# A change to a kernel

A Trainium2 kernel in Tile. Each change is traced through the code before it is run; then its result is given, and at the end why.

## The inputs

From the reference program:

~~~python
D_MODEL = 1024
BATCH = 1
SEQ = 512
DEPTH = 2
HEAD_DIM = 64
SWA_Q_HEADS = 8
SWA_KV_HEADS = 2
WINDOW = 128
BLOCK = 128
DIFF_HEADS = 4
DIFF_QK_DIM = 64
DIFF_V_DIM = 2 * DIFF_QK_DIM
D_FF = ((8 * D_MODEL // 3 + 127) // 128) * 128
CONV_WIDTH = 3
ROPE_THETA = 10000.0
EPS = 1e-6
NEG = -1e30
SWA_Q = SWA_Q_HEADS * HEAD_DIM
SWA_KV = SWA_KV_HEADS * HEAD_DIM
DIFF_Q = DIFF_HEADS * 2 * DIFF_QK_DIM
DIFF_V = DIFF_HEADS * DIFF_V_DIM
IN_COLS = SWA_Q + 2 * SWA_KV + 2 * DIFF_Q + DIFF_V
MIX_WIDTH = SWA_Q + DIFF_V
kernel_name = "hybrid_swa_sink_diffattn_convglu"
_drawn_inputs = setup_inputs
def setup_inputs(seed: int = 0) -> dict:
    key = jax.random.key(seed)
    ks = jax.random.split(key, 20)
    f32 = jnp.float32
    nrm = lambda k, shp, sc: jax.random.normal(k, shp, f32) * sc
    L = DEPTH
    return {
        "x": nrm(ks[0], (BATCH, SEQ, D_MODEL), 1.0),
        "g_attn": 1.0 + nrm(ks[1], (L, D_MODEL), 0.02),
        "w_in": nrm(ks[2], (L, D_MODEL, IN_COLS), D_MODEL ** -0.5),
        "qn_a": 1.0 + nrm(ks[3], (L, HEAD_DIM), 0.02),
        "kn_a": 1.0 + nrm(ks[4], (L, HEAD_DIM), 0.02),
        "sink": nrm(ks[5], (L, SWA_Q_HEADS), 0.5),
        "qn_b": 1.0 + nrm(ks[6], (L, DIFF_QK_DIM), 0.02),
        "kn_b": 1.0 + nrm(ks[7], (L, DIFF_QK_DIM), 0.02),
        "lq1": nrm(ks[8], (L, DIFF_QK_DIM), 0.1),
        "lk1": nrm(ks[9], (L, DIFF_QK_DIM), 0.1),
        "lq2": nrm(ks[10], (L, DIFF_QK_DIM), 0.1),
        "lk2": nrm(ks[11], (L, DIFF_QK_DIM), 0.1),
        "subln": 1.0 + nrm(ks[12], (L, DIFF_V_DIM), 0.02),
        "w_out": nrm(ks[13], (L, MIX_WIDTH, D_MODEL), MIX_WIDTH ** -0.5),
        "g_ffn": 1.0 + nrm(ks[14], (L, D_MODEL), 0.02),
        "w_up": nrm(ks[15], (L, D_MODEL, 2 * D_FF), D_MODEL ** -0.5),
        "conv_w": nrm(ks[16], (L, CONV_WIDTH, D_FF), CONV_WIDTH ** -0.5),
        "conv_b": nrm(ks[17], (L, D_FF), 0.02),
        "w_down": nrm(ks[18], (L, D_FF, D_MODEL), D_FF ** -0.5),
    }
def setup_inputs(seed=0):
    import zlib
    import numpy as np
    out = dict(_drawn_inputs(seed))
    spreads = {}
    factors = {'qn_a': 8.0,
     'kn_a': 8.0,
     'sink': 8.0,
     'qn_b': 4.513,
     'kn_b': 4.176,
     'lq1': 4.022,
     'lk2': 3.483,
     'subln': 4.042,
     'g_ffn': 3.007,
     'conv_b': 4.45}
    for name, (base, spread) in spreads.items():
        noise = np.random.default_rng([zlib.crc32(name.encode()), seed]).standard_normal(out[name].shape)
        drawn = base * np.exp(spread * noise) if base else spread * noise
        out[name] = __import__('jax').numpy.asarray(drawn.astype(out[name].dtype))
    for name, factor in factors.items():
        out[name] = (out[name] * factor).astype(out[name].dtype)
    return out
~~~

## The kernel

This version passes the check below. Parts that the changes do not touch are left out, as marked.

~~~python
import math
from contextlib import ExitStack
import numpy as np
import concourse.bass as bass
import concourse.tile as tile
from concourse import mybir
from concourse._compat import with_exitstack
F32 = mybir.dt.float32
F32R = mybir.dt.float32r
AF = mybir.ActivationFunctionType
ALU = mybir.AluOpType
AX = mybir.AxisListType.X
P = 128
S = 512
D = 1024
NK = D // P
NT = S // P
DEPTH = 2
HD = 64
D_FF = 2816
NF = D_FF // P
EPS = 1e-6
NEG = -1e30
FF_PARTS = ((0, 12), (12, 22))
CHUNKS = ("akv", "aq0", "aq1", "bv0", "bq0", "bk0", "bv1", "bq1", "bk1")
CW = 256
ATT = 92.0
AHEAD = 3
LAG = 2
RP = 7
YP = 3
SMP = 12
EARLY_IN = 4
FIRST_SQ = 4
N_COL = NK + NK + 3 * NF + NF + 1
N_ROW = 4 * HD + 8 + 4 * HD
# ... lines 37 to 53 left out
):
    nc = tc.nc
    PSUM = bass.MemoryType.PSUM
    const = ctx.enter_context(tc.tile_pool(name="const", bufs=1))
    sb = ctx.enter_context(tc.tile_pool(name="sb", bufs=1))
    ps = ctx.enter_context(tc.tile_pool(name="ps", bufs=1, space=PSUM))
    def pair(name):
        return sb.tile([P, 2, S], F32R, tag="pair", bufs=8, name=name)
    def keep(name):
        return sb.tile([P, 2, S], F32R, tag="keep", bufs=10, name=name)
    def hid(name, part):
        return sb.tile([P, S], F32R, tag=f"hid{part}", bufs=NK, name=name)
    def prob(name):
        return sb.tile([P, S], F32R, tag="prob", bufs=6, name=name)
    def tmp(name, n=S):
        return sb.tile([P, n], F32, tag="tmp", bufs=7, name=name)
    def rp(name):
        return sb.tile([P, CW], F32, tag="rp", bufs=RP, name=name)
    def yp(name):
        return sb.tile([P, CW], F32, tag="yp", bufs=YP, name=name)
    def small(name, n):
        return sb.tile([P, n], F32, tag="small", bufs=28, name=name)
    def smp(name, n):
        return sb.tile([P, n], F32, tag="smp", bufs=SMP, name=name)
    def mm(name):
        return ps.tile([P, S], F32, tag="mm", bufs=2, name=name)
    def at(name):
        return ps.tile([P, S], F32, tag="at", bufs=4, name=name)
    def accum(name):
        return ps.tile([P, S], F32, tag="acc", bufs=1, name=name)
    def tq(name):
        return ps.tile([P, S], F32, tag="tq", bufs=1, name=name)
    cyc = {"i": 0}
    def wide(name):
        cyc["i"] += 1
        return (mm, at, at)[cyc["i"] % 3](name)
    def run(gen):
        for _ in gen:
            pass
    def chain(*gens):
        for g in gens:
            yield from g
    def weave(*tracks):
        live = [[g, total, 0.0, None] for g, total in tracks]
        while live:
            free = [v for v in live if v[3] is None or v[3]()]
            tr = min(free, key=lambda v: v[2] / v[1])
            try:
                step = next(tr[0])
                tr[3] = step if callable(step) else None
                if tr[3] is None:
                    tr[2] += step
            except StopIteration:
                live.remove(tr)
    x_sb = [const.tile([P, S], F32, name=f"x{k}") for k in range(NK)]
    x_v = xT.rearrange("(k p) s -> p k s", p=P)
    out_v = out.rearrange("(k p) s -> p k s", p=P)
    ident = const.tile([P, P], F32, name="ident")
    cols = const.tile([P, DEPTH, N_COL], F32, name="cols")
    rope_sb = const.tile([P, 2, NT, HD], F32, name="rope_sb")
    mask_sb = const.tile([P, 3 * P], F32, name="mask_sb")
    ones = const.tile([P, 1], F32, name="ones")
    nhalf = const.tile([P, 1], F32, name="nhalf")
# ... lines 117 to 132 left out
        for pi, (f0, f1) in enumerate(FF_PARTS):
# ... lines 134 to 141 left out
    def emit_unit():
        i = state["emitted"]
        src, (k, n), kind = units[i]
        raw = sb.tile([P, k, n], F32, tag="wr", bufs=2, name=f"wr{i}")
        hi = sb.tile([P, k, n], F32R, tag="wh", bufs=3, name=f"wh{i}")
        lo = sb.tile([P, k, n], F32R, tag="wl", bufs=3, name=f"wl{i}")
# ... lines 148 to 154 left out
    def next_unit():
        while state["emitted"] < min(len(units), state["used"] + 1 + AHEAD):
            emit_unit()
        u = ready[state["used"]]
        state["used"] += 1
        return u
    def mm3(acc, a, b, start, stop):
        nc.tensor.matmul(acc, lhsT=a[0], rhs=b[0], start=start, stop=False)
        nc.tensor.matmul(acc, lhsT=a[0], rhs=b[1], start=False, stop=False)
        nc.tensor.matmul(acc, lhsT=a[1], rhs=b[0], start=False, stop=stop)
    class Norm:
        def __init__(self, l, base, name):
            self.l, self.base, self.name = l, base, name
            self.first = l == 0 and base == 0
            self.x = []
            self.hi = [None] * NK
            self.lo = [None] * NK
            self.part = [sb.tile([P, S], F32, tag="sum", bufs=1, name=f"{name}_sum")]
        def add(self, k, x):
            g = cols[:, self.l, self.base + k:self.base + k + 1]
            self.hi[k] = hid(f"{self.name}_h{k}", 0)
            self.lo[k] = hid(f"{self.name}_l{k}", 1)
            nc.scalar.activation(self.hi[k], x, AF.Copy, scale=g)
            nc.vector.scalar_tensor_tensor(out=self.lo[k], in0=x, scalar=g, in1=self.hi[k],
                                           op0=ALU.mult, op1=ALU.subtract)
            self.x.append(x)
        def square(self, k):
            if self.first and k == FIRST_SQ:
                self.part.append(tmp(f"{self.name}_sum2"))
            sq = self.part[-1] if k == 0 or self.first and k == FIRST_SQ else tmp(f"{self.name}_q{k}")
            if self.first and k < FIRST_SQ:
                nc.gpsimd.tensor_tensor(out=sq, in0=self.x[k], in1=self.x[k], op=ALU.mult)
            else:
                nc.scalar.activation(sq, self.x[k], AF.Square)
            if sq is not self.part[-1]:
                eng = nc.vector if self.first and k >= FIRST_SQ else nc.gpsimd
                eng.tensor_tensor(out=self.part[-1], in0=self.part[-1], in1=sq, op=ALU.add)
# ... lines 192 to 203 left out
    def rsqrt(o, i):
        nc.gpsimd.tensor_tensor(out=o, in0=i, in1=nhalf.broadcast_to([P, i.shape[1]]), op=ALU.pow)
    def split_out(hi, lo, src):
        nc.scalar.copy(hi, src)
        nc.vector.tensor_tensor(out=lo, in0=src, in1=hi, op=ALU.subtract)
    warm = const.tile([P, 1], F32, name="warm")
    nc.scalar.activation(warm, ones, AF.Copy, scale=ones)
# ... lines 211 to 225 left out
    for l in range(depth):
        lam_init = 0.8 - 0.6 * math.exp(-0.3 * l)
        rows = sb.tile([P, N_ROW], F32, tag="rows", bufs=1, name=f"rows{l}")
        nc.sync.dma_start(rows, row_par[l:l + 1, :].partition_broadcast(P))
        tabs = [None] * 4
        def make_tabs(which):
            for i in which:
                tabs[i] = sb.tile([P, 2, NT, HD], F32, tag=f"tab{i}", bufs=1, name=f"tab{l}_{i}")
# ... lines 234 to 244 left out
        sink = rows[:, 256:264]
        nsink = sb.tile([P, 8], F32, tag="nsink", bufs=2, name=f"nsink{l}")
# ... lines 247 to 255 left out
        nlam = sb.tile([P, 1], F32, tag="nlam", bufs=2, name=f"nlam{l}")
# ... lines 257 to 261 left out
        h_in = norm
        def project(name, done, alloc):
            w = [next_unit(), next_unit()]
            for t in range(NT):
                bank = alloc(f"pj{l}_{name}_{t}")
                for k in range(NK):
                    mm3(bank[:, :CW],
                        (h_in.hi[k][:, t * P:(t + 1) * P], h_in.lo[k][:, t * P:(t + 1) * P]),
                        (w[k // 4][0][:, k % 4, :], w[k // 4][1][:, k % 4, :]), k == 0, k == NK - 1)
                    if k % 4 == 3:
                        if k == NK - 1:
                            done(bank, t)
                        yield 1.3
        def qk_out(bank, t, n, tab, dst, nm, rq):
            nh = n // HD
            nm = f"{nm}{l}_{t}"
            if n == P:
                raw = bank
            else:
                raw = rp(f"raw_{nm}")
                nc.scalar.activation(raw, bank[:, :n], AF.Copy, scale=r_tok[:, t:t + 1])
            sq = rp(f"sq_{nm}")[:, :n]
            nc.scalar.activation(sq, raw, AF.Square)
            ss = smp(f"ss_{nm}", nh)
            nc.vector.tensor_reduce(out=ss, in_=sq.rearrange("p (h d) -> p h d", d=HD), axis=AX, op=ALU.add)
            sv = smp(f"sv_{nm}", nh)
            rv = raw.rearrange("p (h d) -> p h d", d=HD)
            if rq is None:
                nc.vector.tensor_scalar(out=sv, in0=ss, scalar1=1.0 / HD, scalar2=EPS, op0=ALU.mult, op1=ALU.add)
                rs = smp(f"rs_{nm}", nh)
                rsqrt(rs, sv)
                nc.vector.tensor_tensor(out=rv, in0=rv, in1=rs.unsqueeze(2).broadcast_to([P, nh, HD]), op=ALU.mult)
            else:
                nc.vector.tensor_scalar(out=sv, in0=ss, scalar1=EPS * HD, scalar2=None, op0=ALU.add)
                rsqrt(rq, sv)
            tb = sq
            sv_ = tab[:, 1, t].rearrange("p (two d) -> p two d", two=2).unsqueeze(1).broadcast_to([P, nh, 2, 32])
            (nc.vector if nm[1] == "a" else nc.gpsimd).tensor_tensor(out=tb.rearrange("p (h two d) -> p h two d", two=2, d=32),
                                    in0=raw.rearrange("p (h two d) -> p h two d", two=2, d=32)[:, :, ::-1, :],
                                    in1=sv_, op=ALU.mult)
            cv = tab[:, 0, t].unsqueeze(1).broadcast_to([P, nh, HD])
            nc.gpsimd.tensor_tensor(out=rv, in0=rv, in1=cv, op=ALU.mult)
            nc.gpsimd.tensor_tensor(out=raw, in0=raw, in1=tb, op=ALU.add)
            tr = tq(f"tr_{nm}")
            nb = n // P
            for b in range(nb):
                nc.tensor.transpose(tr[:, b * P:(b + 1) * P], raw[:, b * P:(b + 1) * P], ident)
            split_out(dst[0][:, :, t * P:(t + 1) * P] if nb > 1 else dst[0][:, t * P:(t + 1) * P],
                      dst[1][:, :, t * P:(t + 1) * P] if nb > 1 else dst[1][:, t * P:(t + 1) * P],
                      tr[:, :n].rearrange("p (b q) -> p b q", q=P) if nb > 1 else tr[:, :n])
        def v_out(src, hi, lo, t):
            nc.scalar.activation(hi, src, AF.Copy, scale=r_tok[:, t:t + 1])
            nc.vector.scalar_tensor_tensor(out=lo, in0=src, scalar=r_tok[:, t:t + 1], in1=hi,
                                           op0=ALU.mult, op1=ALU.subtract)
        ka_t, va_t = keep(f"ka{l}"), keep(f"va{l}")
        ka = (ka_t[:, 0], ka_t[:, 1])
        va = (va_t[:, 0], va_t[:, 1])
        def akv_done(bank, t):
            raw = rp(f"raw_kv{l}_{t}")
            nc.scalar.activation(raw, bank[:, :CW], AF.Copy, scale=r_tok[:, t:t + 1])
            split_out(va[0][:, t * P:(t + 1) * P], va[1][:, t * P:(t + 1) * P], raw[:, P:])
            qk_out(raw[:, :P], t, P, tabs[1], ka, "ka", None)
        run(project("akv", akv_done, at))
        rqa = sb.tile([P, NT, 4, 2], F32, tag="rqa", bufs=1, name=f"rqa{l}")
        rqb = sb.tile([P, NT, 4, 2], F32, tag="rqb", bufs=1, name=f"rqb{l}")
        qa = [(pair(f"qah{l}_{i}"), pair(f"qal{l}_{i}")) for i in range(2)]
        def proj_a(i, alloc):
            yield from project(f"aq{i}", lambda bank, t: qk_out(
                bank, t, CW, tabs[0], qa[i], f"qa{i}", rqa[:, t, 2 * i:2 * i + 2, :].rearrange("p a b -> p (a b)")), alloc)
        qk = {}
        banks = iter((mm, mm, at, at, at, at, mm, mm))
        run(proj_a(0, lambda name: next(banks)(name)))
        run(proj_a(1, lambda name: next(banks)(name)))
        y_hi = [None] * 8
        y_lo = [None] * 8
        ya = [(keep(f"yh{l}_{i}"), keep(f"yl{l}_{i}")) for i in range(2)]
        for i in range(4):
            y_hi[i], y_lo[i] = ya[i // 2][0][:, i % 2], ya[i // 2][1][:, i % 2]
        def a_scores(ip, qb):
            kb0, kb1 = max(qb - 1, 0), min(qb + 2, NT)
            n = (kb1 - kb0) * P
            m0 = (kb0 - qb + 1) * P
            nm = f"a{l}_{ip}_{qb}"
            q, k = qa[ip], ka
            mx = small(f"mx_{nm}", 4)
            so = []
            for i in range(2):
                sc = [at(f"sc_{nm}_{i}_{g}") for g in range(2)]
                for j, (u, v) in enumerate(((0, 0), (0, 1), (1, 0))):
                    for g in range(2):
                        rs = slice(g * HD, (g + 1) * HD)
                        nc.tensor.matmul(sc[g][:, :n], lhsT=q[u][rs, i, qb * P:(qb + 1) * P],
                                         rhs=k[v][rs, kb0 * P:kb1 * P], start=j == 0, stop=j == 2)
                for g in range(2):
                    s = tmp(f"so_{nm}_{i}_{g}")
                    nc.vector.tensor_tensor_reduce(out=s[:, :n], in0=sc[g][:, :n], in1=mask_sb[:, m0:m0 + n],
                                                   op0=ALU.add, op1=ALU.max, scale=1.0, scalar=-3.0e38,
                                                   accum_out=mx[:, 2 * i + g:2 * i + g + 1])
                    so.append(s)
                yield 1.0
            by_g = lambda v: v.rearrange("p (g i) -> p i g", g=2)[:, 2 * ip:2 * ip + 2, :]
            pairs = lambda v: v.rearrange("p (i g) -> p i g", g=2)
            rq = rqa[:, qb, 2 * ip:2 * ip + 2, :]
            ngm = small(f"ng_{nm}", 4)
            nc.vector.tensor_tensor(out=pairs(mx), in0=pairs(mx), in1=rq, op=ALU.mult)
            nc.vector.scalar_tensor_tensor(out=pairs(ngm), in0=pairs(mx), scalar=-1.0, in1=by_g(nsink),
                                           op0=ALU.mult, op1=ALU.min)
            dn = small(f"dn_{nm}", 4)
            nc.vector.tensor_tensor(out=pairs(dn), in0=pairs(ngm), in1=by_g(sink), op=ALU.add)
            es = small(f"es_{nm}", 4)
            nc.scalar.activation(es, dn, AF.Exp)
            ls = small(f"ls_{nm}", 4)
            for i in range(4):
                nc.scalar.activation(so[i][:, :n], so[i][:, :n], AF.Exp, bias=ngm[:, i:i + 1],
                                     scale=rqa[:, qb, 2 * ip + i // 2, i % 2:i % 2 + 1],
                                     accum_out=ls[:, i:i + 1])
            nc.vector.tensor_tensor(out=ls, in0=ls, in1=es, op=ALU.add)
            rl = small(f"rl_{nm}", 4)
            nc.vector.reciprocal(rl, ls)
            for i in range(4):
                nc.vector.tensor_scalar(out=so[i][:, :n], in0=so[i][:, :n], scalar1=rl[:, i:i + 1], scalar2=None,
                                        op0=ALU.mult)
            a_so[ip, qb] = so
        def a_values(ip, qb):
            kb0, kb1 = max(qb - 1, 0), min(qb + 2, NT)
            nkb = kb1 - kb0
            nm = f"a{l}_{ip}_{qb}"
            so = a_so.pop((ip, qb))
            pv = accum(f"pv_{nm}")
            pb = []
            for b in range(nkb):
                tr = at(f"pt_{nm}_{b}")
                for g in range(2):
                    for i in range(2):
                        o = (2 * g + i) * P
                        nc.tensor.transpose(tr[:, o:o + P], so[2 * i + g][:, b * P:(b + 1) * P], ident)
                ph = prob(f"ph_{nm}_{b}")
                pl = prob(f"pl_{nm}_{b}")
                split_out(ph, pl, tr)
                pb.append((ph, pl))
                yield 0.5
            for b in range(nkb):
                kb = kb0 + b
                mm3(pv, (va[0][:, kb * P:(kb + 1) * P], va[1][:, kb * P:(kb + 1) * P]), pb[b],
                    b == 0, b == nkb - 1)
                yield 0.65
            for g in range(2):
                rs = slice(g * HD, (g + 1) * HD)
                o = slice(qb * P, (qb + 1) * P)
                split_out(ya[ip][0][rs, :, o], ya[ip][1][rs, :, o],
                          pv[rs, g * 2 * P:(g + 1) * 2 * P].rearrange("p (a q) -> p a q", q=P))
        a_so = {}
        vb = {}
        def bv_done(half, bank, t):
            if t % 2 == 0:
                v = keep(f"vb{l}_{half}_{t}")
                vb[half, t // 2] = (v[:, 0], v[:, 1])
            o = slice(t % 2 * CW, t % 2 * CW + CW)
            v_out(bank[:, :CW], vb[half, t // 2][0][:, o], vb[half, t // 2][1][:, o], t)
        b_st = {}
        def b_scores(half, qb, j):
            h = 2 * half + j
            if j == 0:
                b_st[half, qb] = small(f"bl{l}_{half}_{qb}", 4)
            lsum = b_st[half, qb]
            nm = f"b{l}_{h}_{qb}"
            mx = small(f"mx_{nm}", 2)
            rq = rqb[:, qb, h, :]
            q, k = qk[half]
            e = []
            sc = [at(f"sc_{nm}_{c}") for c in range(2)]
            for i, (u, v) in enumerate(((0, 0), (0, 1), (1, 0))):
                for c in range(2):
                    rs = slice(c * HD, (c + 1) * HD)
                    nc.tensor.matmul(sc[c], lhsT=q[u][rs, j, qb * P:(qb + 1) * P], rhs=k[v][rs, j, :],
                                     start=i == 0, stop=i == 2)
            for c in range(2):
                nc.vector.tensor_reduce(out=mx[:, c:c + 1], in_=sc[c], axis=AX, op=ALU.max)
            nc.vector.scalar_tensor_tensor(out=mx, in0=mx, scalar=-1.0, in1=rq, op0=ALU.mult, op1=ALU.mult)
            for c in range(2):
                e.append(tmp(f"e_{nm}_{c}"))
                nc.scalar.activation(e[c], sc[c], AF.Exp, bias=mx[:, c:c + 1], scale=rq[:, c:c + 1],
                                     accum_out=lsum[:, 2 * j + c:2 * j + c + 1])
                yield 0.65
            rl = small(f"rl_{nm}", 1)
            nc.vector.reciprocal(rl, lsum[:, 2 * j + 1:2 * j + 2])
            al = small(f"al_{nm}", 1)
            nc.vector.tensor_scalar(out=al, in0=lsum[:, 2 * j:2 * j + 1], scalar1=rl, scalar2=nlam,
                                    op0=ALU.mult, op1=ALU.mult)
            nc.vector.scalar_tensor_tensor(out=e[0], in0=e[1], scalar=al, in1=e[0], op0=ALU.mult, op1=ALU.add)
            b_st[half, qb, j] = e[0]
        def b_values(half, qb, j):
# ... lines 454 to 459 left out
            tr = (mm if half and j else at)(f"wt_{nm}")
            for b in range(NT):
                nc.tensor.transpose(tr[:, b * P:(b + 1) * P], w[:, b * P:(b + 1) * P], ident)
            wh, wl = prob(f"wth_{nm}"), prob(f"wtl_{nm}")
            split_out(wh, wl, tr)
            yield 0.5
            for first in (True, False):
                for b in range(NT):
                    vh, vl = (v[:, b % 2 * CW + j * P:b % 2 * CW + j * P + P] for v in vb[half, b // 2])
                    o = slice(b * P, (b + 1) * P)
                    if first:
                        nc.tensor.matmul(yb[:, j * P:(j + 1) * P], lhsT=wh[:, o], rhs=vh, start=b == 0, stop=False)
                        nc.tensor.matmul(yb[:, j * P:(j + 1) * P], lhsT=wh[:, o], rhs=vl, start=False, stop=False)
                    else:
                        nc.tensor.matmul(yb[:, j * P:(j + 1) * P], lhsT=wl[:, o], rhs=vh, start=False, stop=b == NT - 1)
            yield 1.3
        def b_norm(half, qb):
            nm = f"yb{l}_{half}_{qb}"
            yb = b_st.pop((half, qb, "acc"))[:, :2 * P]
            lsum = b_st.pop((half, qb)).rearrange("p (t c) -> p t c", c=2)[:, :, 0]
            le = small(f"le_{nm}", 2)
            nc.vector.scalar_tensor_tensor(out=le, in0=lsum, scalar=EPS / (1.0 - lam_init) ** 2, in1=lsum,
                                           op0=ALU.mult, op1=ALU.mult)
            y = yp(f"y_{nm}")
            nc.scalar.copy(y, yb)
            sq = yp(f"sq_{nm}")
            nc.scalar.activation(sq, y, AF.Square)
            ss = small(f"ss_{nm}", 2)
            nc.vector.tensor_reduce(out=ss, in_=sq.rearrange("p (t d) -> p t d", d=P), axis=AX, op=ALU.add)
            g2 = (1.0 - lam_init) ** 2
            nc.vector.scalar_tensor_tensor(out=ss, in0=ss, scalar=1.0 / (P * g2), in1=le, op0=ALU.mult, op1=ALU.add)
            rr = small(f"rr_{nm}", 2)
            rsqrt(rr, ss)
            yv = y.rearrange("p (t d) -> p t d", d=P)
            nc.vector.tensor_tensor(out=yv, in0=yv, in1=rr.unsqueeze(2).broadcast_to([P, 2, P]), op=ALU.mult)
            yield 0.1
            tr = tq(f"tr_{nm}")
            for j in range(2):
                nc.tensor.transpose(tr[:, j * P:(j + 1) * P], y[:, j * P:(j + 1) * P], ident)
            if qb == 0:
                yh, yl = keep(f"yh{l}_b{half}"), keep(f"yl{l}_b{half}")
                b_st[half, "y"] = (yh, yl)
                for j in range(2):
                    y_hi[4 + 2 * half + j], y_lo[4 + 2 * half + j] = yh[:, j], yl[:, j]
            yh, yl = (v[:, :, qb * P:(qb + 1) * P] for v in b_st[half, "y"])
            trv = tr[:, :2 * P].rearrange("p (a q) -> p a q", q=P)
            sg = cols[:, l, c3:c3 + 1]
            nc.scalar.activation(yh, trv, AF.Copy, scale=sg)
            nc.vector.scalar_tensor_tensor(out=yl, in0=trv, scalar=sg, in1=yh, op0=ALU.mult, op1=ALU.subtract)
            b_st["yb", half, qb] = True
            yield 0.25
        def attend():
            seq = [("a", qb, ip) for ip in range(2) for qb in range(NT)]
            seq += [(half, qb, j) for half in range(2) for qb in range(NT) for j in range(2)]
            waiting, norms = [], []
            def values():
                kind, qb, j = waiting.pop(0)
                if kind == "a":
                    yield from a_values(j, qb)
                    if (qb, j) == (NT - 1, 1):
                        b_st["ya"] = True
                else:
                    yield from b_values(kind, qb, j)
                    while norms:
                        yield from norms.pop(0)
                    if j == 1:
                        norms.append(b_norm(kind, qb))
                        yield next(norms[0])
            for kind, qb, j in seq:
                if kind == "a":
                    yield from a_scores(j, qb)
                else:
                    if (qb, j) == (0, 0):
                        yield lambda: ("done", kind) in qk
                    yield from b_scores(kind, qb, j)
                waiting.append((kind, qb, j))
                while len(waiting) > (1 if kind == "a" else LAG):
                    yield from values()
            while waiting:
                yield from values()
            while norms:
                yield from norms.pop(0)
        def proj_b(half):
            qk[half] = ((pair(f"bqh{l}_{half}"), pair(f"bql{l}_{half}")), (pair(f"bkh{l}_{half}"), pair(f"bkl{l}_{half}")))
            yield from project(f"bv{half}", lambda bank, t: bv_done(half, bank, t), mm)
            yield from project(f"bq{half}", lambda bank, t: qk_out(
                bank, t, CW, tabs[2], qk[half][0], f"bq{half}",
                rqb[:, t, 2 * half:2 * half + 2, :].rearrange("p a b -> p (a b)")), mm)
            yield from project(f"bk{half}", lambda bank, t: qk_out(
                bank, t, CW, tabs[3], qk[half][1], f"bk{half}", None), mm)
            qk["done", half] = True
        norm = Norm(l, c0, f"nf{l}")
        def out_pass(p, alloc):
            k0, nk = ((0, 4), (4, 2))[p]
            yield lambda: ("ya" if p == 0 else ("yb", 0, NT - 1)) in b_st
            for d in range(NK):
                if d * nk % 8 == 0:
                    w = next_unit()
                acc = alloc(f"wo{l}_{p}_{d}")
                for k in range(nk):
                    kk = d * nk % 8 + k
                    mm3(acc, (w[0][:, kk, :], w[1][:, kk, :]), (y_hi[k0 + k], y_lo[k0 + k]), k == 0, k == nk - 1)
                    if k % 2:
                        yield 1.3
                nc.vector.tensor_tensor(out=x_sb[d], in0=x_sb[d], in1=acc, op=ALU.add)
        def out_last(half, w, alloc):
            yield lambda: ("yb", 1, 2 * half + 1) in b_st
            o = slice(half * CW, (half + 1) * CW)
            for d in range(NK):
                acc = alloc(f"wo{l}_2_{half}_{d}")[:, :CW]
                wh, wl = w[d // 4]
                for i, (a, y) in enumerate(((wh, y_hi), (wl, y_hi), (wh, y_lo))):
                    for k in range(2):
                        nc.tensor.matmul(acc, lhsT=a[:, 2 * d % 8 + k, :], rhs=y[6 + k][:, o],
                                         start=i + k == 0, stop=i + k == 3)
                nc.vector.tensor_tensor(out=x_sb[d][:, o], in0=x_sb[d][:, o], in1=acc, op=ALU.add)
                yield 0.65
                if half:
                    norm.add(d, x_sb[d])
                    if d > 1:
                        norm.square(d - 2)
        w_last = []
        def out_tail():
            yield lambda: ("yb", 1, 1) in b_st
            w_last.extend([next_unit(), next_unit()])
            yield from out_last(0, w_last, mm)
        weave((attend(), ATT),
              (chain(proj_b(0), proj_b(1), out_pass(0, mm), out_pass(1, mm), out_tail()), 98.6))
        run(out_last(1, w_last, wide))
        norm.square(NK - 2)
        norm.square(NK - 1)
# ... lines 591 to 600 left out
        for pi, (f0, f1) in enumerate(FF_PARTS):
            act = []
            for f in range(f0, f1):
# ... lines 604 to 617 left out
                nc.vector.scalar_tensor_tensor(out=cv, in0=g[:, 0:S], scalar=cw[0], in1=cv, op0=ALU.mult, op1=ALU.add)
                nc.vector.scalar_tensor_tensor(out=cv, in0=g[:, 2:S + 2], scalar=cw[2], in1=cv, op0=ALU.mult, op1=ALU.add)
                nc.scalar.activation(cv, cv, AF.Silu)
                nc.gpsimd.tensor_tensor(out=cv, in0=cv, in1=rb, op=ALU.mult)
                nc.vector.tensor_tensor(out=cv, in0=cv, in1=acc[1], op=ALU.mult)
                a = (pair if f % 2 else keep)(f"act{l}_{f}")
                split_out(a[:, 0], a[:, 1], cv)
                act.append((a[:, 0], a[:, 1]))
            last = pi == len(FF_PARTS) - 1
            for d in range(NK):
# ... lines 628 to 645 left out
def _lay_out(inp):
    a = {k: np.asarray(v) for k, v in inp.items()}
    L = DEPTH
# ... lines 649 to 652 left out
    qb0, kb0, vb0 = 768, 1280, 1792
# ... lines 654 to 668 left out
    for i, (f0, f1) in enumerate(FF_PARTS):
# ... lines 670 to 681 left out
    tab = np.stack([np.concatenate([c, c], 1), np.concatenate([-s, s], 1)]).astype(np.float32)
    tab = np.ascontiguousarray(tab.reshape(2, NT, P, HD).transpose(2, 0, 1, 3))
# ... lines 684 to 689 left out
def _build(nc, arrays, depth=DEPTH):
    ap = {n: nc.dram_tensor(n, v.shape, F32, kind="ExternalInput").ap() for n, v in arrays.items()}
    out = nc.dram_tensor("outT", (D, S), F32, kind="ExternalOutput").ap()
    with tile.TileContext(nc, schedule_with_timeline_sim=True) as tc:
        kernel_body(
            tc, ap["xT"], ap["w_in"], ap["w_out0"], ap["w_out1"], ap["w_up"],
            tuple(ap[f"w_down{i}"] for i in range(len(FF_PARTS))), ap["col_par"], ap["row_par"],
            ap["rope"], ap["mask"], ap["ident"], out, depth)
def kernel(**inputs):
    import concourse.bacc as bacc
    from concourse.bass_utils import run_bass_kernel_spmd
    arrays = {**_lay_out(inputs), **_shape_constants()}
    nc = bacc.Bacc("TRN2", target_bir_lowering=False, num_devices=1)
    _build(nc, arrays)
    r = run_bass_kernel_spmd(nc, [arrays], core_ids=[0])
    return np.ascontiguousarray(r.results[0]["outT"].T)[None]
~~~

## The check

Each version is built for the chip and then run in the instruction-level simulator with its race detector on. The run must end, and the outputs must be finite and agree with the reference within bounds. A version can fail by a data race, a semaphore race, a deadlock, NaN or inf, wrong values, a read of memory that it has not written, or a refusal by the build. The simulator fills memory that was never written with NaN and refuses most reads of bytes that still belong to an earlier tile. Tile gives a tile its slot at its first write; tiles of one tag take their slots in the order in which the code first writes them, while other ready work may be reordered; a deadlock over slots is found when the kernel is built.

## Change 1, to the kernel above

~~~diff
--- before.py
+++ after.py
@@ -24,10 +24,11 @@
 FF_PARTS = ((0, 12), (12, 22))
 CHUNKS = ("akv", "aq0", "aq1", "bv0", "bq0", "bk0", "bv1", "bq1", "bk1")
 CW = 256
-ATT = 92.0
+ATT = 73.0
+REST = 107.0
 AHEAD = 3
 LAG = 2
-RP = 7
+RP = 4
 YP = 3
 SMP = 12
 EARLY_IN = 4
@@ -57,10 +58,14 @@
     const = ctx.enter_context(tc.tile_pool(name="const", bufs=1))
     sb = ctx.enter_context(tc.tile_pool(name="sb", bufs=1))
     ps = ctx.enter_context(tc.tile_pool(name="ps", bufs=1, space=PSUM))
-    def pair(name):
-        return sb.tile([P, 2, S], F32R, tag="pair", bufs=8, name=name)
-    def keep(name):
-        return sb.tile([P, 2, S], F32R, tag="keep", bufs=10, name=name)
+    def blk(name, dtype=F32R):
+        return sb.tile([P, 2, S], dtype, tag="blk", bufs=10, name=name)
+    def kset(name):
+        return sb.tile([P, 4, S], F32R, tag="kk", bufs=3, name=name)
+    def rd(name):
+        return sb.tile([P, 2 * CW], F32, tag="rd", bufs=2, name=name)
+    def qd(name):
+        return sb.tile([P, S], F32R, tag="qd", bufs=4, name=name)
     def hid(name, part):
         return sb.tile([P, S], F32R, tag=f"hid{part}", bufs=NK, name=name)
     def prob(name):
@@ -272,13 +277,11 @@
                         if k == NK - 1:
                             done(bank, t)
                         yield 1.3
-        def qk_out(bank, t, n, tab, dst, nm, rq):
+        def normed(bank, t, raw, tab, nm, rq, twice=None):
+            n = raw.shape[1]
             nh = n // HD
             nm = f"{nm}{l}_{t}"
-            if n == P:
-                raw = bank
-            else:
-                raw = rp(f"raw_{nm}")
+            if bank is not None:
                 nc.scalar.activation(raw, bank[:, :n], AF.Copy, scale=r_tok[:, t:t + 1])
             sq = rp(f"sq_{nm}")[:, :n]
             nc.scalar.activation(sq, raw, AF.Square)
@@ -301,140 +304,159 @@
                                     in1=sv_, op=ALU.mult)
             cv = tab[:, 0, t].unsqueeze(1).broadcast_to([P, nh, HD])
             nc.gpsimd.tensor_tensor(out=rv, in0=rv, in1=cv, op=ALU.mult)
-            nc.gpsimd.tensor_tensor(out=raw, in0=raw, in1=tb, op=ALU.add)
+            if twice is None:
+                nc.gpsimd.tensor_tensor(out=raw, in0=raw, in1=tb, op=ALU.add)
+            else:
+                both = lambda v: v.rearrange("p (h d) -> p h d", d=HD).unsqueeze(2).broadcast_to([P, nh, 2, HD])
+                nc.gpsimd.tensor_tensor(out=twice.rearrange("p (h u d) -> p h u d", u=2, d=HD), in0=both(raw),
+                                        in1=both(tb), op=ALU.add)
+        def k_twice(bank, t, raw, tab, nm, hi, lo):
+            nh = raw.shape[1] // HD
+            tw = rd(f"tw_{nm}{l}_{t}")[:, :nh * P]
+            normed(bank, t, raw, tab, nm, None, tw)
+            tr = tq(f"tr_{nm}{l}_{t}")
+            for h in range(nh):
+                nc.tensor.transpose(tr[:, h * P:(h + 1) * P], tw[:, h * P:(h + 1) * P], ident)
+            split_out(hi[:, :, t * P:(t + 1) * P], lo[:, :, t * P:(t + 1) * P],
+                      tr[:, :nh * P].rearrange("p (h q) -> p h q", q=P))
+        def q_stack(pairs, nm):
             tr = tq(f"tr_{nm}")
-            nb = n // P
-            for b in range(nb):
-                nc.tensor.transpose(tr[:, b * P:(b + 1) * P], raw[:, b * P:(b + 1) * P], ident)
-            split_out(dst[0][:, :, t * P:(t + 1) * P] if nb > 1 else dst[0][:, t * P:(t + 1) * P],
-                      dst[1][:, :, t * P:(t + 1) * P] if nb > 1 else dst[1][:, t * P:(t + 1) * P],
-                      tr[:, :n].rearrange("p (b q) -> p b q", q=P) if nb > 1 else tr[:, :n])
+            for i, q in enumerate(pairs):
+                nc.tensor.transpose(tr[:, i * P:(i + 1) * P], q, ident)
+            trv = tr[:, :2 * P].rearrange("p (i q) -> p i q", q=P)
+            st = qd(f"q_{nm}").rearrange("p (i c q) -> p i c q", c=2, q=P)
+            for c in range(2):
+                a, o = slice(c * HD, (c + 1) * HD), slice((1 - c) * HD, (2 - c) * HD)
+                nc.scalar.copy(st[a, :, c], trv[a])
+                nc.vector.tensor_tensor(out=st[o, :, c], in0=trv[a], in1=st[a, :, c], op=ALU.subtract)
+            return st
         def v_out(src, hi, lo, t):
             nc.scalar.activation(hi, src, AF.Copy, scale=r_tok[:, t:t + 1])
             nc.vector.scalar_tensor_tensor(out=lo, in0=src, scalar=r_tok[:, t:t + 1], in1=hi,
                                            op0=ALU.mult, op1=ALU.subtract)
-        ka_t, va_t = keep(f"ka{l}"), keep(f"va{l}")
-        ka = (ka_t[:, 0], ka_t[:, 1])
-        va = (va_t[:, 0], va_t[:, 1])
+        ka = kset(f"ka{l}")
+        va = blk(f"va{l}").rearrange("p a s -> p (a s)").rearrange("p (t x e) -> p t x e", t=NT, e=HD)
         def akv_done(bank, t):
             raw = rp(f"raw_kv{l}_{t}")
             nc.scalar.activation(raw, bank[:, :CW], AF.Copy, scale=r_tok[:, t:t + 1])
-            split_out(va[0][:, t * P:(t + 1) * P], va[1][:, t * P:(t + 1) * P], raw[:, P:])
-            qk_out(raw[:, :P], t, P, tabs[1], ka, "ka", None)
+            split_out(va[:, t, 0:4:3, :], va[:, t, 1:3, :], raw[:, P:].rearrange("p (g e) -> p g e", e=HD))
+            k_twice(None, t, raw[:, :P], tabs[1], "ka", ka[:, 0:2], ka[:, 2:4])
         run(project("akv", akv_done, at))
         rqa = sb.tile([P, NT, 4, 2], F32, tag="rqa", bufs=1, name=f"rqa{l}")
         rqb = sb.tile([P, NT, 4, 2], F32, tag="rqb", bufs=1, name=f"rqb{l}")
-        qa = [(pair(f"qah{l}_{i}"), pair(f"qal{l}_{i}")) for i in range(2)]
+        def q_tile(name):
+            return blk(name, F32).rearrange("p a s -> p (a s)").rearrange("p (t c) -> p t c", t=NT)
+        qa = [q_tile(f"qa{l}_{i}") for i in range(2)]
         def proj_a(i, alloc):
-            yield from project(f"aq{i}", lambda bank, t: qk_out(
-                bank, t, CW, tabs[0], qa[i], f"qa{i}", rqa[:, t, 2 * i:2 * i + 2, :].rearrange("p a b -> p (a b)")), alloc)
+            yield from project(f"aq{i}", lambda bank, t: normed(
+                bank, t, qa[i][:, t], tabs[0], f"qa{i}",
+                rqa[:, t, 2 * i:2 * i + 2, :].rearrange("p a b -> p (a b)")), alloc)
         qk = {}
         banks = iter((mm, mm, at, at, at, at, mm, mm))
         run(proj_a(0, lambda name: next(banks)(name)))
         run(proj_a(1, lambda name: next(banks)(name)))
         y_hi = [None] * 8
         y_lo = [None] * 8
-        ya = [(keep(f"yh{l}_{i}"), keep(f"yl{l}_{i}")) for i in range(2)]
+        ya = [(blk(f"yh{l}_{i}"), blk(f"yl{l}_{i}")) for i in range(2)]
         for i in range(4):
             y_hi[i], y_lo[i] = ya[i // 2][0][:, i % 2], ya[i // 2][1][:, i % 2]
-        def a_scores(ip, qb):
+        def a_scores(g, qb):
             kb0, kb1 = max(qb - 1, 0), min(qb + 2, NT)
             n = (kb1 - kb0) * P
             m0 = (kb0 - qb + 1) * P
-            nm = f"a{l}_{ip}_{qb}"
-            q, k = qa[ip], ka
+            nm = f"a{l}_{g}_{qb}"
+            if g == 0:
+                a_q[qb] = [q_stack([qa[i][:, qb, :P], qa[i][:, qb, P:]], f"{nm}_{i}") for i in range(2)]
+                yield 0.45
             mx = small(f"mx_{nm}", 4)
             so = []
-            for i in range(2):
-                sc = [at(f"sc_{nm}_{i}_{g}") for g in range(2)]
-                for j, (u, v) in enumerate(((0, 0), (0, 1), (1, 0))):
-                    for g in range(2):
-                        rs = slice(g * HD, (g + 1) * HD)
-                        nc.tensor.matmul(sc[g][:, :n], lhsT=q[u][rs, i, qb * P:(qb + 1) * P],
-                                         rhs=k[v][rs, kb0 * P:kb1 * P], start=j == 0, stop=j == 2)
-                for g in range(2):
-                    s = tmp(f"so_{nm}_{i}_{g}")
-                    nc.vector.tensor_tensor_reduce(out=s[:, :n], in0=sc[g][:, :n], in1=mask_sb[:, m0:m0 + n],
-                                                   op0=ALU.add, op1=ALU.max, scale=1.0, scalar=-3.0e38,
-                                                   accum_out=mx[:, 2 * i + g:2 * i + g + 1])
-                    so.append(s)
-                yield 1.0
-            by_g = lambda v: v.rearrange("p (g i) -> p i g", g=2)[:, 2 * ip:2 * ip + 2, :]
-            pairs = lambda v: v.rearrange("p (i g) -> p i g", g=2)
-            rq = rqa[:, qb, 2 * ip:2 * ip + 2, :]
+            for i in range(4):
+                sc = at(f"sc_{nm}_{i}")
+                for u in range(2):
+                    nc.tensor.matmul(sc[:, :n], lhsT=a_q[qb][i // 2][:, i % 2, g], rhs=ka[:, 2 * u + g, kb0 * P:kb1 * P],
+                                     start=u == 0, stop=u == 1)
+                s = tmp(f"so_{nm}_{i}")
+                nc.vector.tensor_tensor_reduce(out=s[:, :n], in0=sc[:, :n], in1=mask_sb[:, m0:m0 + n],
+                                               op0=ALU.add, op1=ALU.max, scale=1.0, scalar=-3.0e38,
+                                               accum_out=mx[:, i:i + 1])
+                so.append(s)
+                yield 0.3
+            rq = rqa[:, qb, :, g]
             ngm = small(f"ng_{nm}", 4)
-            nc.vector.tensor_tensor(out=pairs(mx), in0=pairs(mx), in1=rq, op=ALU.mult)
-            nc.vector.scalar_tensor_tensor(out=pairs(ngm), in0=pairs(mx), scalar=-1.0, in1=by_g(nsink),
+            nc.vector.tensor_tensor(out=mx, in0=mx, in1=rq, op=ALU.mult)
+            nc.vector.scalar_tensor_tensor(out=ngm, in0=mx, scalar=-1.0, in1=nsink[:, 4 * g:4 * g + 4],
                                            op0=ALU.mult, op1=ALU.min)
             dn = small(f"dn_{nm}", 4)
-            nc.vector.tensor_tensor(out=pairs(dn), in0=pairs(ngm), in1=by_g(sink), op=ALU.add)
+            nc.vector.tensor_tensor(out=dn, in0=ngm, in1=sink[:, 4 * g:4 * g + 4], op=ALU.add)
             es = small(f"es_{nm}", 4)
             nc.scalar.activation(es, dn, AF.Exp)
             ls = small(f"ls_{nm}", 4)
             for i in range(4):
                 nc.scalar.activation(so[i][:, :n], so[i][:, :n], AF.Exp, bias=ngm[:, i:i + 1],
-                                     scale=rqa[:, qb, 2 * ip + i // 2, i % 2:i % 2 + 1],
-                                     accum_out=ls[:, i:i + 1])
+                                     scale=rqa[:, qb, i, g:g + 1], accum_out=ls[:, i:i + 1])
             nc.vector.tensor_tensor(out=ls, in0=ls, in1=es, op=ALU.add)
             rl = small(f"rl_{nm}", 4)
             nc.vector.reciprocal(rl, ls)
             for i in range(4):
                 nc.vector.tensor_scalar(out=so[i][:, :n], in0=so[i][:, :n], scalar1=rl[:, i:i + 1], scalar2=None,
                                         op0=ALU.mult)
-            a_so[ip, qb] = so
-        def a_values(ip, qb):
+            a_so[g, qb] = so
+        def a_values(g, qb):
             kb0, kb1 = max(qb - 1, 0), min(qb + 2, NT)
             nkb = kb1 - kb0
-            nm = f"a{l}_{ip}_{qb}"
-            so = a_so.pop((ip, qb))
+            nm = f"a{l}_{g}_{qb}"
+            so = a_so.pop((g, qb))
             pv = accum(f"pv_{nm}")
             pb = []
             for b in range(nkb):
                 tr = at(f"pt_{nm}_{b}")
-                for g in range(2):
-                    for i in range(2):
-                        o = (2 * g + i) * P
-                        nc.tensor.transpose(tr[:, o:o + P], so[2 * i + g][:, b * P:(b + 1) * P], ident)
+                for i in range(4):
+                    nc.tensor.transpose(tr[:, i * P:(i + 1) * P], so[i][:, b * P:(b + 1) * P], ident)
                 ph = prob(f"ph_{nm}_{b}")
                 pl = prob(f"pl_{nm}_{b}")
                 split_out(ph, pl, tr)
                 pb.append((ph, pl))
-                yield 0.5
+                yield 0.45
             for b in range(nkb):
-                kb = kb0 + b
-                mm3(pv, (va[0][:, kb * P:(kb + 1) * P], va[1][:, kb * P:(kb + 1) * P]), pb[b],
-                    b == 0, b == nkb - 1)
-                yield 0.65
-            for g in range(2):
-                rs = slice(g * HD, (g + 1) * HD)
+                v = va[:, kb0 + b, 2 * g:2 * g + 2, :].rearrange("p x e -> p (x e)")
+                for p in pb[b]:
+                    nc.tensor.matmul(pv, lhsT=v, rhs=p, start=b == 0 and p is pb[b][0],
+                                     stop=b == nkb - 1 and p is pb[b][1])
+                yield 0.46
+            rs, ro = slice(g * HD, (g + 1) * HD), slice((1 - g) * HD, (2 - g) * HD)
+            y = rd(f"y_{nm}")
+            nc.scalar.copy(y[rs, :S], pv[ro])
+            nc.vector.tensor_tensor(out=y[rs, :S], in0=pv[rs], in1=y[rs, :S], op=ALU.add)
+            for ip in range(2):
                 o = slice(qb * P, (qb + 1) * P)
                 split_out(ya[ip][0][rs, :, o], ya[ip][1][rs, :, o],
-                          pv[rs, g * 2 * P:(g + 1) * 2 * P].rearrange("p (a q) -> p a q", q=P))
-        a_so = {}
+                          y[rs, 2 * ip * P:(2 * ip + 2) * P].rearrange("p (a q) -> p a q", q=P))
+        a_so, a_q = {}, {}
         vb = {}
         def bv_done(half, bank, t):
             if t % 2 == 0:
-                v = keep(f"vb{l}_{half}_{t}")
-                vb[half, t // 2] = (v[:, 0], v[:, 1])
-            o = slice(t % 2 * CW, t % 2 * CW + CW)
-            v_out(bank[:, :CW], vb[half, t // 2][0][:, o], vb[half, t // 2][1][:, o], t)
+                vb[half, t // 2] = blk(f"vb{l}_{half}_{t}").rearrange("p a s -> p (a s)").rearrange(
+                    "p (t j u e) -> p t j u e", t=2, j=2, u=2)
+            v = vb[half, t // 2][:, t % 2]
+            v_out(bank[:, :CW].rearrange("p (j e) -> p j e", j=2), v[:, :, 0, :], v[:, :, 1, :], t)
         b_st = {}
         def b_scores(half, qb, j):
             h = 2 * half + j
+            q, k = qk[half]
             if j == 0:
                 b_st[half, qb] = small(f"bl{l}_{half}_{qb}", 4)
+                b_st[half, qb, "q"] = q_stack([q[:, qb, :P], q[:, qb, P:]], f"b{l}_{half}_{qb}")
+                yield 0.22
             lsum = b_st[half, qb]
             nm = f"b{l}_{h}_{qb}"
             mx = small(f"mx_{nm}", 2)
             rq = rqb[:, qb, h, :]
-            q, k = qk[half]
             e = []
             sc = [at(f"sc_{nm}_{c}") for c in range(2)]
-            for i, (u, v) in enumerate(((0, 0), (0, 1), (1, 0))):
-                for c in range(2):
-                    rs = slice(c * HD, (c + 1) * HD)
-                    nc.tensor.matmul(sc[c], lhsT=q[u][rs, j, qb * P:(qb + 1) * P], rhs=k[v][rs, j, :],
-                                     start=i == 0, stop=i == 2)
+            for c in range(2):
+                for u in range(2):
+                    nc.tensor.matmul(sc[c], lhsT=b_st[half, qb, "q"][:, j, c], rhs=k[u][:, 2 * j + c, :],
+                                     start=u == 0, stop=u == 1)
             for c in range(2):
                 nc.vector.tensor_reduce(out=mx[:, c:c + 1], in_=sc[c], axis=AX, op=ALU.max)
             nc.vector.scalar_tensor_tensor(out=mx, in0=mx, scalar=-1.0, in1=rq, op0=ALU.mult, op1=ALU.mult)
@@ -442,7 +464,7 @@
                 e.append(tmp(f"e_{nm}_{c}"))
                 nc.scalar.activation(e[c], sc[c], AF.Exp, bias=mx[:, c:c + 1], scale=rq[:, c:c + 1],
                                      accum_out=lsum[:, 2 * j + c:2 * j + c + 1])
-                yield 0.65
+                yield 0.46
             rl = small(f"rl_{nm}", 1)
             nc.vector.reciprocal(rl, lsum[:, 2 * j + 1:2 * j + 2])
             al = small(f"al_{nm}", 1)
@@ -462,26 +484,24 @@
                 nc.tensor.transpose(tr[:, b * P:(b + 1) * P], w[:, b * P:(b + 1) * P], ident)
             wh, wl = prob(f"wth_{nm}"), prob(f"wtl_{nm}")
             split_out(wh, wl, tr)
-            yield 0.5
-            for first in (True, False):
+            yield 0.45
+            for w, u in ((wh, 2), (wl, 1)):
                 for b in range(NT):
-                    vh, vl = (v[:, b % 2 * CW + j * P:b % 2 * CW + j * P + P] for v in vb[half, b // 2])
-                    o = slice(b * P, (b + 1) * P)
-                    if first:
-                        nc.tensor.matmul(yb[:, j * P:(j + 1) * P], lhsT=wh[:, o], rhs=vh, start=b == 0, stop=False)
-                        nc.tensor.matmul(yb[:, j * P:(j + 1) * P], lhsT=wh[:, o], rhs=vl, start=False, stop=False)
-                    else:
-                        nc.tensor.matmul(yb[:, j * P:(j + 1) * P], lhsT=wl[:, o], rhs=vh, start=False, stop=b == NT - 1)
-            yield 1.3
+                    v = vb[half, b // 2][:, b % 2, j, :u, :].rearrange("p u e -> p (u e)")
+                    nc.tensor.matmul(yb[:, 2 * j * P:(2 * j + u) * P], lhsT=w[:, b * P:(b + 1) * P], rhs=v,
+                                     start=u == 2 and b == 0, stop=u == 1 and b == NT - 1)
+            yield 0.92
         def b_norm(half, qb):
             nm = f"yb{l}_{half}_{qb}"
-            yb = b_st.pop((half, qb, "acc"))[:, :2 * P]
+            yb = b_st.pop((half, qb, "acc")).rearrange("p (j u e) -> p j u e", j=2, u=2)
             lsum = b_st.pop((half, qb)).rearrange("p (t c) -> p t c", c=2)[:, :, 0]
             le = small(f"le_{nm}", 2)
             nc.vector.scalar_tensor_tensor(out=le, in0=lsum, scalar=EPS / (1.0 - lam_init) ** 2, in1=lsum,
                                            op0=ALU.mult, op1=ALU.mult)
             y = yp(f"y_{nm}")
-            nc.scalar.copy(y, yb)
+            yv = y.rearrange("p (t d) -> p t d", d=P)
+            nc.scalar.copy(yv, yb[:, :, 0, :])
+            nc.vector.tensor_tensor(out=yv, in0=yb[:, :, 1, :], in1=yv, op=ALU.add)
             sq = yp(f"sq_{nm}")
             nc.scalar.activation(sq, y, AF.Square)
             ss = small(f"ss_{nm}", 2)
@@ -490,14 +510,13 @@
             nc.vector.scalar_tensor_tensor(out=ss, in0=ss, scalar=1.0 / (P * g2), in1=le, op0=ALU.mult, op1=ALU.add)
             rr = small(f"rr_{nm}", 2)
             rsqrt(rr, ss)
-            yv = y.rearrange("p (t d) -> p t d", d=P)
             nc.vector.tensor_tensor(out=yv, in0=yv, in1=rr.unsqueeze(2).broadcast_to([P, 2, P]), op=ALU.mult)
             yield 0.1
             tr = tq(f"tr_{nm}")
             for j in range(2):
                 nc.tensor.transpose(tr[:, j * P:(j + 1) * P], y[:, j * P:(j + 1) * P], ident)
             if qb == 0:
-                yh, yl = keep(f"yh{l}_b{half}"), keep(f"yl{l}_b{half}")
+                yh, yl = blk(f"yh{l}_b{half}"), blk(f"yl{l}_b{half}")
                 b_st[half, "y"] = (yh, yl)
                 for j in range(2):
                     y_hi[4 + 2 * half + j], y_lo[4 + 2 * half + j] = yh[:, j], yl[:, j]
@@ -509,7 +528,7 @@
             b_st["yb", half, qb] = True
             yield 0.25
         def attend():
-            seq = [("a", qb, ip) for ip in range(2) for qb in range(NT)]
+            seq = [("a", qb, g) for qb in range(NT) for g in range(2)]
             seq += [(half, qb, j) for half in range(2) for qb in range(NT) for j in range(2)]
             waiting, norms = [], []
             def values():
@@ -540,13 +559,13 @@
             while norms:
                 yield from norms.pop(0)
         def proj_b(half):
-            qk[half] = ((pair(f"bqh{l}_{half}"), pair(f"bql{l}_{half}")), (pair(f"bkh{l}_{half}"), pair(f"bkl{l}_{half}")))
+            qk[half] = (q_tile(f"bq{l}_{half}"), (kset(f"bkh{l}_{half}"), kset(f"bkl{l}_{half}")))
             yield from project(f"bv{half}", lambda bank, t: bv_done(half, bank, t), mm)
-            yield from project(f"bq{half}", lambda bank, t: qk_out(
-                bank, t, CW, tabs[2], qk[half][0], f"bq{half}",
+            yield from project(f"bq{half}", lambda bank, t: normed(
+                bank, t, qk[half][0][:, t], tabs[2], f"bq{half}",
                 rqb[:, t, 2 * half:2 * half + 2, :].rearrange("p a b -> p (a b)")), mm)
-            yield from project(f"bk{half}", lambda bank, t: qk_out(
-                bank, t, CW, tabs[3], qk[half][1], f"bk{half}", None), mm)
+            yield from project(f"bk{half}", lambda bank, t: k_twice(
+                bank, t, rp(f"raw_bk{half}{l}_{t}"), tabs[3], f"bk{half}", *qk[half][1]), mm)
             qk["done", half] = True
         norm = Norm(l, c0, f"nf{l}")
         def out_pass(p, alloc):
@@ -584,7 +603,7 @@
             w_last.extend([next_unit(), next_unit()])
             yield from out_last(0, w_last, mm)
         weave((attend(), ATT),
-              (chain(proj_b(0), proj_b(1), out_pass(0, mm), out_pass(1, mm), out_tail()), 98.6))
+              (chain(proj_b(0), proj_b(1), out_pass(0, mm), out_pass(1, mm), out_tail()), REST))
         run(out_last(1, w_last, wide))
         norm.square(NK - 2)
         norm.square(NK - 1)
@@ -620,7 +639,13 @@
                 nc.scalar.activation(cv, cv, AF.Silu)
                 nc.gpsimd.tensor_tensor(out=cv, in0=cv, in1=rb, op=ALU.mult)
                 nc.vector.tensor_tensor(out=cv, in0=cv, in1=acc[1], op=ALU.mult)
-                a = (pair if f % 2 else keep)(f"act{l}_{f}")
+                if f - f0 < 10:
+                    a = blk(f"act{l}_{f}")
+                elif f - f0 == 10:
+                    last_act = kset(f"act{l}_{f}")
+                    a = last_act[:, 0:2]
+                else:
+                    a = last_act[:, 2:4]
                 split_out(a[:, 0], a[:, 1], cv)
                 act.append((a[:, 0], a[:, 1]))
             last = pi == len(FF_PARTS) - 1
~~~

### Trace

1. The diff in order.
 - Constants: `ATT` 73, `REST` 107, `RP` 4.
 - Pools: tags `pair` (8) and `keep` (10) become `blk` (10 slots of [P,2,S]), `kk` (3 slots of [P,4,S]), `rd` (2) and `qd` (4).
 - `qk_out` becomes `normed`, `k_twice` and `q_stack`, the last two using the one-bank tag `tq`.
 - Layouts: `ka` is one `kset`, `va` is a `blk` in [t,x,e] order, and `qa` and `bq` are fp32 `blk` tiles.
 - `a_scores`/`a_values` go by (g, qb) with stacked operands, and halves are summed through `y`.
 - `bv_done`, `b_scores`, `b_values` and `b_norm` take the stacked layout.
 - `attend` orders A by qb then g, `proj_b` takes two `kset`s per half, the weave total becomes `REST`, and the activations use `blk` and `kk`.

2. Stacked product. Does `q_stack` write all it reads? For c=0, `nc.scalar.copy(st[a, :, c], trv[a])` fills partitions 0-63 with hi, and the subtract fills 64-127 with lo from `trv[a]` and `st[a]`, both starting at partition 0. For c=1 the halves swap. All 128 partitions are written before the matmul. `k_twice` duplicates each head, so K holds k in both halves: u=0 gives (qh+ql)·kh and u=1 gives (qh+ql)·kl. Values sound.

3. `va`. Hi goes to x=0 and 3, lo to x=1 and 2. For g=0 the pair is (hi, lo), for g=1 (lo, hi). `pv[rs]` is the hi part and `pv[ro]` the lo part. `nc.scalar.copy(y[rs, :S], pv[ro])` followed by the add gives the sum. One PSUM input per Vector instruction, with both inputs starting at the same partition. Closed.

4. `yb` in one bank. Group j=0 covers columns 0-255 and j=1 covers 256-511, each with a start matmul. The Trainium skill's PSUM page says a start clears the has_written bits of the whole bank in the written quadrants and leaves the data. Is group 0 still accumulating then? `b_values` for j=0 issues its last `wl` matmul before j=1 starts, and matmuls complete in program order. Closed, apart from lines 454 to 459, which are left out and name `yb`.

5. Weave positions, taking the step numbers printed.
 - Rest track: one `project` is 8 yields of 1.3 = 10.4. `proj_b(0)` ends at 31.2, bv1 at 41.6, bq1 at 52.0, bk1 at 62.4. bk1's t=0 `done` runs in the step that starts at 53.3, a fraction 53.3/107 = 0.498.
 - Attend track: A scores cost 1.65 (g=0) or 1.2 (g=1), values 0.91 per key block (2, 3, 3, 2). Scores of (3, g=0) start at 20.38, and `values(3,0)` ends at 27.78. `b_scores(0,0,0)` starts there, fraction 0.38, after `("done", 0)` at 0.29.
 - Then: (0,0,1) ends 29.84, `a_values` for qb=3, g=1 31.66, scores (0,1,0) 32.80, values 34.17, scores (0,1,1) 35.09, values plus first norm step 36.56. `q_stack` for (0, qb=2) is at 36.56/73 = 0.501. Continuing through scores and values of qb=1 and 2, `q_stack` for (0, qb=3) is at 41.71/73 = 0.571, and scores (0,3,1) end at 45.39/73 = 0.62.
 - Unseen yields in `b_values` could only place attend later.

6. `blk` at half 1. First writes: va, qa0, qa1, four ya, two vb0 and bq0 make ten. vb1_0 (fraction 0.304) and vb1_2 (0.352) take the slots of qa0 and qa1, whose last reads are `q_stack` at 20.38/73 = 0.279. bq1 (0.401) needs va, whose last matmul is at 31.2/73 = 0.427, later in the code. Does that close a cycle? `a_values` for qb=3 uses `at`, `prob`, `acc` and `rd`, none held by bq1's copy, so it can run ahead. No cycle there. yh_b0 and yl_b0 (0.535) would need two further releases, which is tight, but the next tag is met earlier.

7. `kk`, 3 slots. `ka = kset(...)` takes slot 0, and `(kset(f"bkh{l}_{half}"), kset(f"bkl{l}_{half}"))` for half 0 takes slots 1 and 2. Half 1 needs a fourth and a fifth tile. bkh1: `ka` is last read in `a_scores` of qb=3, g=1, before 25.96/73 = 0.356, so slot 0 frees. bkl1 needs bkh0 or bkl0. Their last readers are `rhs=k[u][:, 2 * j + c, :]` with u=0 and u=1, so both are live until scores (0,3,1), near 0.61.

8. Is the late release merely a stall? bkl1's first write is the subtract in `split_out(hi[...], lo[...], tr[...])` inside `k_twice` for bk1, t=0. Its source is `tr = tq(f"tr_{nm}{l}_{t}")`, and `tq` has `bufs=1`. That bank stays held until the subtract has read it. The subtract waits for a `kk` slot.

9. What does the slot's release need? Scores (0,3,0) and (0,3,1) read `b_st[half, qb, "q"]`, made by `q_stack` at qb=3, which opens with `tr = tq(f"tr_{nm}")`. That tile is first written at 0.571 in the code, after bk1's t=0 at 0.498, and tiles of one tag are first written in code order. So this `tr` cannot take the bank until bk1's `tr` is released.
 The circle: `tr` of bk1 t=0 waits on bkl1's slot, that slot waits on scores (0,3,1), these wait on `q_stack` (0, qb=3), and that waits on the one `tq` bank.

10. Could reordering open it? Other ready work may run ahead, but no other tile of `kk` can be freed: bkh1 itself is live for half 1, and bkh0 and bkl0 have identical last reads. `tq` has one bank and no second reader order. The gap 0.498 to 0.571 is 5.3 units of attend, far more than one weave step, so small differences in hidden yields do not reverse it. In the old code the k tiles came from `pair` with 8 slots: qa four, half 0 four, and half 1 reused qa's four, freed by the A scores, so no such wait existed.

11. Remaining places. `rd` holds `tw` and `y` with short lives. The activations take ten `blk`, then one `kk` in halves 0:2 and 2:4, for 12 and 10 tiles, which matches `FF_PARTS`. SBUF: 72 tiles-KiB of the old tags against 40 + 24 + 4 + 8 = 76, less 3 KiB from `RP`, so about 1 KiB of growth per partition.

12. Weighing. The arithmetic of the stacked form holds in steps 2 to 4. The circle in steps 7 to 10 arises in layer 0 from slot counts and code order alone, and is met while the schedule is built, before any value is computed. The forecast is a deadlock over slots of `kk` and `tq`.

Verdict before the run: it deadlocks (chance of passing: 7 in 100).

### Result

The version deadlocked.

~~~text
DeadlockException: Deadlock detected!
Tile tr_b0_0_2_2374 (needed by I-2375, InstMatmult from kernel.py::325) is waiting for a slot of tag 'tq' of pool 'ps' (bufs=1); all of that tag's slots are held by tr_bk10_0_2353.
Tile bkl0_1_1723 (needed by I-2359, InstTensorTensor from kernel.py::213) is waiting for a slot of tag 'kk' of pool 'sb' (bufs=3); all of that tag's slots are held by bkh0_0_759, bkh0_1_1722, bkl0_0_760.
Tile tw_bk10_3_2595 (needed by I-2608, InstTensorTensor from kernel.py::311) is waiting for a slot of tag 'rd' of pool 'sb' (bufs=2); all of that tag's slots are held by tw_bk10_1_2437, tw_bk10_2_2513.
Tile wh25_3040 (needed by I-3043, InstTensorCopy from kernel.py::156) is waiting for a slot of tag 'wh' of pool 'sb' (bufs=3); all of that tag's slots are held by wh22_2738, wh23_2848, wh24_2957.
Tile wr27_3281 (needed by I-3284, InstDMACopy from kernel.py::153) is waiting for a slot of tag 'wr' of pool 'sb' (bufs=2); all of that tag's slots are held by wr25_3039, wr26_3155.
If the tiles on a line above must be live at the same time, raise bufs= for their tag or give some of them another tag.
  line 728, in kernel: _build(nc, arrays)
  line 718, in _build: with tile.TileContext(nc, schedule_with_timeline_sim=True) as tc:
~~~

## Trying a fix

Steps 7 to 10 found this. `tr_bk10_0_2353` holds the one `tq` bank, `bkl0_1_1723` lacks a `kk` slot, and `tr_b0_0_2_2374` is already the blocked `q_stack`: qb=2, not step 9's qb=3. Half 1's projections must follow half 0's attention in code order.

~~~diff
--- before.py
+++ after.py
@@ -513,4 +513,6 @@
             nc.vector.tensor_tensor(out=yv, in0=yv, in1=rr.unsqueeze(2).broadcast_to([P, 2, P]), op=ALU.mult)
             yield 0.1
+            if half and qb == 0:
+                yield lambda: ("out", 0) in b_st
             tr = tq(f"tr_{nm}")
             for j in range(2):
@@ -550,4 +552,8 @@
                 else:
                     if (qb, j) == (0, 0):
+                        while waiting:
+                            yield from values()
+                        while norms:
+                            yield from norms.pop(0)
                         yield lambda: ("done", kind) in qk
                     yield from b_scores(kind, qb, j)
@@ -560,4 +566,5 @@
                 yield from norms.pop(0)
         def proj_b(half):
+            yield lambda: half == 0 or ("yb", 0, NT - 1) in b_st
             qk[half] = (q_tile(f"bq{l}_{half}"), (kset(f"bkh{l}_{half}"), kset(f"bkl{l}_{half}")))
             yield from project(f"bv{half}", lambda bank, t: bv_done(half, bank, t), mm)
@@ -582,4 +589,5 @@
                         yield 1.3
                 nc.vector.tensor_tensor(out=x_sb[d], in0=x_sb[d], in1=acc, op=ALU.add)
+            b_st["out", p] = True
         def out_last(half, w, alloc):
             yield lambda: ("yb", 1, 2 * half + 1) in b_st
~~~

Draining half 0 before `proj_b(1)` frees both its `kk` tiles first. It also prevents a hidden `blk` circle: `yl_b0` would have been an eleventh tile while `tq` was held. With half 1, four `ya`, two `yb0`, two `vb1` and `bq1` leave one slot, so `b_norm(1, 0)` waits for `out_pass(0)` to free `ya`. No space is added. The gates cannot block each other; left-out lines and the space total remain the risk. Chance of passing: 77 in 100.

The patched version passed the check.

The pass confirms that the gates together break the circle; the patched version was not run on a chip. They order more than needed: "must follow" is too strong, since holding back only `bk1` until half 0's last scores would break this circle. In the code's order, half 1's projections no longer overlap half 0's attention. The `blk` circle is not proven, nor is the need for the `("out", 0)` gate; `yl_b0` would count twelfth, not "eleventh".

## Why change 1 failed

The deciding rule is in the check's description: a tile gets its slot at its first write, in code order within a tag. The Result shows the held slots that close the circle. A one-bank source stays occupied while its reader waits for a destination slot. Before the change, `pair` had 8 slots, and half 1 reused those of `qa`, which the A scores free.

On a chip. The build stops while the instructions are being ordered, so no program exists and nothing reaches a chip.

The trace in hindsight. Steps 7 to 10 decided it; their slot counts and the held bank hold. Recounted: 53.3/107 = 0.498, 36.56/73 = 0.501, 41.71/73 = 0.571, 45.39/73 = 0.62, and 72 against 76 KiB less 3.

Step 9 closes the circle through query block 3, but block 2 is already stopped, as step 5's 0.501 against 0.498 allows. Step 4 leaned on the left-out lines 454 to 459, and step 5 on unseen yields of `b_values`. Step 11's "short lives" in `rd` did not hold once the circle had closed: the message shows `tw_bk10_1_2437` and `tw_bk10_2_2513` filling that tag, since their transposes need the held `tq` bank. The "tight" `blk` count of step 6 does not appear in the message; the patched version keeps `bufs=10` but changes the order, so its pass does not settle whether that count would have blocked. The stacked arithmetic of steps 2 to 4 is kept in the patched version, whose outputs agreed with the reference.

To carry over. When a change moves tiles into a new tag with few slots, count those live across the overlap of two phases, and ask what a stalled first write keeps held. Here a one-bank transpose tag linked the later half's write to the reads that would free its slot.
